# A change to a kernel

A Trainium2 kernel in Tile. Each change is traced through the code before it is run; then its result is given, and at the end why.

## The inputs

From the reference program:

~~~python
D_MODEL = 1024
BATCH = 1
SEQ = 128
DEPTH = 2
DEC_BATCH = 1
DEC_SEQ = 512
PAST_LEN = 128
GRID_W = 64
N_EVEN = (DEPTH + 1) // 2
N_ODD = DEPTH // 2
EPS = 1e-6
ROPE_BASE = 10000.0
Q_BLOCK = 128
F32 = jnp.float32
MLA_HEADS = 8
MLA_NOPE = 64
MLA_ROPE = 32
MLA_QK = MLA_NOPE + MLA_ROPE
MLA_V = 64
Q_LORA = 384
KV_LORA = 256
GDN_HEADS = 8
GDN_DK = 64
GDN_DV = 64
GDN_CONV = 3
GDN_CHUNK = 64
MLSTM_HEADS = 8
MLSTM_DK = 64
MLSTM_DV = 128
MLSTM_CHUNK = 64
D_FF = -(-8 * D_MODEL // (3 * 256)) * 256
EVEN_SIZES = (Q_LORA, KV_LORA, MLA_ROPE, GDN_HEADS * GDN_DK, GDN_HEADS * GDN_DK,
              GDN_HEADS * GDN_DV, GDN_HEADS * GDN_DV, 2 * GDN_HEADS, 2 * GDN_HEADS)
EVEN_IN = sum(EVEN_SIZES)
EVEN_MIX = MLA_HEADS * MLA_V + GDN_HEADS * GDN_DV
GDN_CONV_CH = GDN_HEADS * (2 * GDN_DK + GDN_DV)
ODD_SIZES = (MLSTM_HEADS * MLSTM_DK, MLSTM_HEADS * MLSTM_DK, MLSTM_HEADS * MLSTM_DV,
             MLSTM_HEADS * MLSTM_DV, 4 * MLSTM_HEADS)
~~~

The reference program's inputs, by name, type and shape:

~~~text
x_prompt: float32 [1, 128, 1024]
x_sample: float32 [1, 512, 1024]
c: float32 [1, 1024]
c_ctx: float32 [1024]
cache_mla_ckv: float32 [1, 1, 128, 256]
cache_mla_krope: float32 [1, 1, 128, 32]
state_gdn: float32 [1, 1, 2, 8, 64, 64]
state_mlstm_C: float32 [1, 1, 2, 8, 64, 128]
state_mlstm_n: float32 [1, 1, 2, 8, 64]
state_mlstm_m: float32 [1, 1, 2, 8]
norm_mix: float32 [2, 1024]
norm_ffn: float32 [2, 1024]
w_ada: float32 [2, 1024, 6144]
b_ada: float32 [2, 6144]
w_ffn_in: float32 [2, 1024, 5632]
w_ffn_out: float32 [2, 2816, 1024]
w_even_in: float32 [1, 1024, 2752]
w_even_out: float32 [1, 1024, 1024]
mla_q_a_norm: float32 [1, 384]
mla_kv_a_norm: float32 [1, 256]
w_mla_uq: float32 [1, 384, 768]
w_mla_ukv: float32 [1, 256, 1024]
mla_q_norm: float32 [1, 96]
mla_k_norm: float32 [1, 96]
gdn_conv: float32 [1, 3, 1536]
gdn_a_log: float32 [1, 2, 8]
gdn_dt_bias: float32 [1, 2, 8]
gdn_out_norm: float32 [1, 64]
w_odd_in: float32 [1, 1024, 3104]
w_odd_out: float32 [1, 1024, 1024]
mlstm_gate_bias: float32 [1, 4, 8]
mlstm_out_norm: float32 [1, 1024]
~~~

## The kernel

This version passes the check below. Parts that the changes do not touch are left out, as marked.

~~~python
from contextlib import ExitStack
import numpy as np
import concourse.bass as bass
import concourse.tile as tile
from concourse import mybir
F32 = mybir.dt.float32
F32R = mybir.dt.float32r
AF = mybir.ActivationFunctionType
ALU = mybir.AluOpType
AX = mybir.AxisListType
PSUM = bass.MemoryType.PSUM
DRAM = bass.MemoryType.DRAM
P = 128
DM = 1024
KD = 8
TS = 512
TP = 128
T = TS + TP
NT = 5
DFF = 2816
NF = 22
EPS = 1e-6
BIG = 1e30
# ... lines 24 to 30 stand in the diff
PARAM_COLS = {}
def _consts():
    p = np.arange(P)
    s, t = p[:, None], p[None, :]
    same = (s // 64) == (t // 64)
    t64 = np.arange(64)[None, :]
    p64 = (p % 64)[:, None]
    rows = np.arange(TS) // 64
    cols = np.arange(TS) % 64
# ... lines 40 to 46 left out
    sn = np.sin(ang).reshape(4, P, 2, 2, 8).copy()
    sn[:, :, :, 0] *= -1
    sin[:, 1:5] = sn.reshape(4, P, 32).transpose(1, 0, 2)
    groups = {
# ... lines 51 to 55 left out
        "conste": [
            ("mf", same & (s <= t)),
            ("mb", same & (s >= t)),
            ("ms", same),
            ("ch0", (s < 64) & (t >= 0)),
            ("ch1", (s >= 64) & (t >= 0)),
# ... lines 62 to 80 left out
    for gn, parts in groups.items():
        off = 0
        for n, a in parts:
            CONST_COLS[n] = (gn, off, a.shape[1])
            off += a.shape[1]
        r[gn] = np.concatenate([a.astype(np.float32) for _, a in parts], axis=1)
# ... lines 87 to 94 left out
def _prep(inp):
# ... lines 96 to 112 left out
    parts = [
        ("nmix", np.concatenate([_fm(g["norm_mix"][l]) for l in range(2)], 1)),
# ... lines 115 to 130 left out
    for n, a in parts:
        PARAM_COLS[n] = (off, a.shape[1])
        off += a.shape[1]
    d["params"] = np.concatenate(parts and [a for _, a in parts], axis=1)
# ... lines 135 to 138 left out
    cq, ckv, kr, gq, gk, gv, gz, ga, gb = np.split(we, np.cumsum([384, 256, 32, 512, 512, 512, 512, 16])[:], axis=1)
    sl = lambda a: a.reshape(DM, 2, 8)[:, :, SLOT].reshape(DM, 16)
    small = np.concatenate([kr, sl(ga), sl(gb), np.zeros((DM, 64), f)], axis=1)
# ... lines 142 to 147 left out
    q, k, v, o, gates = np.split(wo, np.cumsum([512, 512, 1024, 1024]), axis=1)
    gates = np.concatenate([gates, np.zeros((DM, 96), f)], axis=1)
# ... lines 150 to 171 left out
def _finish(r):
    y = r["yT"].reshape(P, KD, T).transpose(1, 0, 2).reshape(DM, T)
    ys = np.ascontiguousarray(y[:, :TS].T)[None]
    yp = np.ascontiguousarray(y[:, TS:].T)[None]
# ... lines 176 to 182 left out
class K:
    def __init__(s, nc, tc, I, O, es, dbg=None):
# ... lines 185 to 190 left out
        s.ps = s.pool("ps", 1, space=PSUM)
        s.pa = s.ps.tile([P, 512], F32, name="pa", tag="pa", bufs=1)
        s.plan, s.parts, s.gen = [], [], None
# ... lines 194 to 198 left out
    def pool(s, name, bufs, es=None, **kw):
        if s.flip and "space" not in kw:
            kw["side"] = "left" if kw.get("side") == "right" else "right"
        if "space" not in kw or kw["space"] == PSUM:
            kw.setdefault("reuse_waits", "tile")
        return (es or s.es).enter_context(s.tc.tile_pool(name=name, bufs=bufs, **kw))
    def load_consts(s, gn, pool):
        t = s.groups[gn] = pool.tile(list(s.I[gn].shape), F32, name=gn)
        s.nc.sync.dma_start(t, s.I[gn])
    def c(s, n):
        gn, o, w = CONST_COLS[n]
        return s.groups[gn][:, o:o + w]
    def p(s, n):
        o, w = PARAM_COLS[n]
        return s.params[:, o:o + w]
# ... lines 214 to 216 left out
    def mm(s):
        return s.ps.tile([P, 2, 512], F32, name=s.nm("mm"), tag="mm", bufs=2)
    def p1(s):
        return s.ps.tile([P, 512], F32, name=s.nm("p1"), tag="p1", bufs=3)
    def bank(s):
        s.turn = (s.turn + 1) % 5
        return (s.mm()[:, 0] if s.turn % 2 else s.p1())[:, :320]
    def t(s, pool, shape, tag, bufs, dt=F32):
        return pool.tile(shape, dt, name=s.nm(tag), tag=tag, bufs=bufs)
# ... lines 226 to 230 left out
    def cut(s, raw, hi, lo):
        s.nc.scalar.copy(hi, raw)
        s.nc.vector.tensor_sub(lo, raw, hi.bitcast(F32))
    def plain(s, key, src, shape):
        raw = s.t(s.w, shape, "wr", WR)
        s.nc.sync.dma_start(raw, src)
        yield 2
        hi, lo = s.slot(shape), s.slot(shape)
        s.cut(raw, hi, lo)
        s.parts.append((2, key, hi, lo))
    def quads(s, key, src):
        nc = s.nc
        raw = [s.t(s.w, [P, KD, P], "wr", WR) for _ in range(2)]
# ... lines 244 to 247 left out
        def comb(x, y, op, eng):
            o = tmp()
            eng.tensor_tensor(o, x, y, op=op)
            return o
        s1 = comb(a21, a22, ALU.add, nc.vector)
        s2 = comb(s1, a11, ALU.subtract, nc.gpsimd)
        s3 = comb(a11, a21, ALU.subtract, nc.gpsimd)
        s4 = comb(a12, s2, ALU.subtract, nc.gpsimd)
        for x in (a11, s1, s2, a12, s3, s4, a22):
            yield 1
# ... lines 258 to 266 stand in the diff
                s.gen = s.quads(key, src) if key[0] == "fs" else s.plain(key, src, shape)
                s.need = next(s.gen)
            if sum(p[0] for p in s.parts) + s.need > WS:
                return
            s.need = next(s.gen, None)
            if s.need is None:
                s.gen = None
    def wload(s, key):
        s.feed()
        _, k, hi, lo = s.parts.pop(0)
        assert k == key, (k, key)
        return hi, lo
    def prod(s, out, wh, wl, op, nk, n):
        for k in range(nk):
            for q, (a, p) in enumerate(((wh, 0), (wh, 1), (wl, 0))):
                s.nc.tensor.matmul(out, a[:, k, :], op(k, n, p), start=(k == 0 and q == 0), stop=(k == nk - 1 and q == 2))
    def lin(s, key, op, nk):
        wh, wl = s.wload(key)
        ps = s.mm()
        for k in range(nk):
            for q, (a, p) in enumerate(((wh, 0), (wh, 1), (wl, 0))):
# ... lines 288 to 293 stand in the diff
        for n, i in jobs:
            o = s.bank()
            s.prod(o, *ws[i], op, nk, n)
            evac(i, n, o)
            if hooks and (n, i) in hooks:
                hooks[n, i]()
    def rms(s, xs, nfeat, pool, tags=(("acc", 1), ("sq", 2))):
        nc = s.nc
        acc = s.t(pool, [P, T], *tags[0])
        for i, x in enumerate(xs):
            if i == 0:
                nc.scalar.activation(acc, x, AF.Square)
            else:
                sq = s.t(pool, [P, T], *tags[1])
                nc.scalar.activation(sq, x, AF.Square)
                nc.vector.tensor_add(acc, acc, sq)
        ps = s.p1()
        for j in range(NT):
            nc.tensor.matmul(ps[:, j:j + 1], acc[:, j * P:(j + 1) * P], s.c("ones")[:, 0:1], start=True, stop=True)
        ms = s.t(pool, [P, NT], "ms", 2)
        nc.vector.tensor_scalar(ms, ps[:, :NT], 1.0 / nfeat, EPS, op0=ALU.mult, op1=ALU.add)
        r = s.t(pool, [P, NT], "rs", 2)
        nc.gpsimd.tensor_tensor(r, ms, s.c("mhalf")[:, :NT], op=ALU.pow)
        return r
    def rb(s, r, pool, tag=("dg", 1)):
        nc = s.nc
        dg = s.t(pool, [P, NT, P], *tag)
        nc.vector.tensor_tensor(dg, s.c("ident").unsqueeze(1).to_broadcast([P, NT, P]),
                                r.unsqueeze(2).to_broadcast([P, NT, P]), op=ALU.mult)
        rb = s.mm()
        nc.tensor.matmul(rb[:, 0, :512], s.c("ones"), dg[:, 0:4, :], start=True, stop=True)
        nc.tensor.matmul(rb[:, 1, :128], s.c("ones"), dg[:, 4, :], start=True, stop=True)
        return rb
    def norm_mod(s, xs, sw, sh, hi, lo, pool, own=False):
        nc = s.nc
        rb = s.rb(s.rms(xs, DM, pool), pool, ("sq", 2) if own else ("dg", 1))
        for k in range(KD):
            t = xs[k] if own else s.t(pool, [P, T], "nt", 2)
            for i, (a, b) in enumerate(((0, TS), (TS, T))):
                nc.vector.scalar_tensor_tensor(t[:, a:b], in0=xs[k][:, a:b], scalar=sw[:, k, i:i + 1],
                                               in1=rb[:, i, :b - a], op0=ALU.mult, op1=ALU.mult)
            for i, (a, b) in enumerate(((0, TS), (TS, T))):
                nc.scalar.activation(hi[:, k, a:b], t[:, a:b], AF.Identity, bias=sh[:, k, i:i + 1])
                nc.vector.scalar_tensor_tensor(lo[:, k, a:b], in0=t[:, a:b], scalar=sh[:, k, i:i + 1],
                                               in1=hi[:, k, a:b].bitcast(F32), op0=ALU.add, op1=ALU.subtract)
    def split(s, full, hi, lo):
        s.nc.scalar.copy(hi, full)
        s.nc.vector.tensor_sub(lo, full, hi.bitcast(F32))
    def ada_init(s):
        nc = s.nc
        cs = s.t(s.base, [P, KD, 32], "cond", 1)
        nc.sync.dma_start(cs, s.I["cond"])
        s.cs = cs
        nc.scalar.activation(s.cs, cs, AF.Silu)
        s.ada = [s.t(s.base, [P, 48, 2], f"ada{l}", 1) for l in range(2)]
# ... lines 349 to 361 stand in the diff
                nc.sync.dma_start(w.rearrange("p (j n) -> p j n", j=2),
# ... lines 363 to 368 stand in the diff
                                 start=(k == 0), stop=(k == KD - 1))
            if k < KD - 1:
# ... lines 371 to 377 stand in the diff
            for j in range(2):
                k0 = j * 8 + b * 4 if b < 2 else b * 8 + j * 4
                ba = s.p("bada")[:, l * 48 + k0:l * 48 + k0 + 4].rearrange("p (g i) -> p g i", i=2)
                nc.vector.tensor_tensor(
                    s.ada[l][:, k0:k0 + 4, :].rearrange("p (g i) r -> p g i r", i=2),
                    tr[:, 2 * j:2 * j + 2], ba.unsqueeze(3).to_broadcast([P, 2, 2, 2]), op=ALU.add)
    def vec(s, l, j):
        return s.ada[l][:, j * 8:(j + 1) * 8, :]
    def scale_w(s, l, j, w):
        r = s.t(s.base, [P, 8, 2], f"sw{l}_{j}", 1)
        s.nc.vector.scalar_tensor_tensor(r, in0=s.vec(l, j), scalar=1.0, in1=w.unsqueeze(2).to_broadcast([P, 8, 2]),
                                         op0=ALU.add, op1=ALU.mult)
        return r
# ... lines 391 to 394 left out
    def tail(s, keys, op, nk, X, gate, norm=None):
        G = 3 if norm else 0
        for o, key in enumerate(keys[:KD - G]):
            ps = s.lin(key, op, nk)
            for n in range(2):
                s.resid(X[:, o, :], ps[:, n], gate, o, n)
                if norm:
                    norm.sq(o, n)
        if not norm:
            return
        def evac(i, n, ps):
            s.resid(X[:, KD - G + i, :], ps, gate, KD - G + i, n)
            norm.sq(KD - G + i, n)
        s.halves(keys[KD - G:], op, nk, evac, {(1, 0): lambda: norm.stats(0), (1, 1): lambda: norm.apply(0)})
    def ffn(s, l, X, norm, ef, nxt=None):
# ... lines 410 to 413 left out
        with ExitStack() as es:
            g2 = s.vec(l, 5)
# ... lines 416 to 422 left out
            def up(f):
                h_, l_ = s.t(ap, [P, T], "ah", 7, F32R), s.t(ap, [P, T], "al", 7, F32R)
                s.split(vs.pop(f), h_, l_)
                ah.append(h_)
                al.append(l_)
# ... lines 428 to 435 left out
            def block(f):
# ... lines 437 to 440 left out
                add = lambda eng, o, x, y: eng.tensor_tensor(o, x, y, op=ALU.add)
                def mul(b):
                    out = s.bank()
                    s.prod(out, *s.wload(key), lambda k, n, p: norm.F[b][:, p, k, :], 4, 0)
                    return out
                p1, p5, u1, u2, c22, c21 = (tmp(x) for x in ("p1", "p5", "u1", "u2", "c22", "c21"))
                nc.scalar.copy(p1, mul("B11"))
                nc.scalar.copy(p5, mul("T1"))
                add(nc.vector, u1, mul("T2"), p1)
                add(nc.vector, a0, mul("B21"), p1)
# ... lines 451 to 460 left out
            for (f0, nf) in FFG:
# ... lines 462 to 465 left out
                for f in range(1 if f0 == 0 else f0, f0 + nf):
# ... lines 467 to 469 left out
                    if f not in vs:
                        pg = s.lin(("fi", l, f, 0), op, KD)
                        nc.scalar.activation(n2(val(f)), pg[:, :, :320], AF.Silu)
# ... lines 473 to 482 left out
def operand(hi, lo):
    return lambda k, n, p: (hi, lo)[p][:, k, 320 * n:320 * n + 320]
HALF = {0: ((0, 0, 320),), 1: ((0, 320, TS), (1, TS, T))}
class Norm:
# ... lines 487 to 490 left out
    def init(s, pool):
        s.hi = s.k.t(pool, [P, KD, T], "hi", 1, F32R)
        s.lo = s.k.t(pool, [P, KD, T], "lo", 1, F32R)
        s.op = operand(s.hi, s.lo)
    def sq(s, o, n):
# ... lines 496 to 504 left out
    def stats(s, n):
        k, nc = s.k, s.k.nc
        ps = k.p1()
        for j, a in enumerate((0, 128, 192)):
            nc.tensor.matmul(ps[:, j:j + 1], s.acc[n][:, a:a + P], k.c("ones")[:, 0:1], start=True, stop=True)
        ms = k.t(s.b, [P, 3], "nms", 2)
        nc.vector.tensor_scalar(ms, ps[:, :3], 1.0 / DM, EPS, op0=ALU.mult, op1=ALU.add)
        s.r = k.t(s.b, [P, 3], "nrs", 2)
        nc.gpsimd.tensor_tensor(s.r, ms, k.c("mhalf")[:, :3], op=ALU.pow)
    def apply(s, n):
# ... lines 515 to 520 left out
        rb = k.p1()
        nc.tensor.matmul(rb[:, :320], k.c("ones"), dg, start=True, stop=True)
        s.rb = rb
        s.put(n)
    def scaled(s, o, n):
        k = s.k
        t = k.t(s.b, [P, 320], "nsq", 2)
        for i, a, b in HALF[n]:
            k.nc.vector.scalar_tensor_tensor(t[:, a - 320 * n:b - 320 * n], in0=s.X[:, o, a:b], scalar=s.sw[:, o, i:i + 1],
                                             in1=s.rb[:, a - 320 * n:b - 320 * n], op0=ALU.mult, op1=ALU.mult)
        return t
    def put(s, n):
        nc = s.k.nc
        for o in range(KD):
            t = s.scaled(o, n)
            for i, a, b in HALF[n]:
                tt = t[:, a - 320 * n:b - 320 * n]
                nc.scalar.activation(s.hi[:, o, a:b], tt, AF.Identity, bias=s.sh[:, o, i:i + 1])
                nc.vector.scalar_tensor_tensor(s.lo[:, o, a:b], in0=tt, scalar=s.sh[:, o, i:i + 1],
                                               in1=s.hi[:, o, a:b].bitcast(F32), op0=ALU.add, op1=ALU.subtract)
class NormF(Norm):
# ... lines 542 to 544 left out
    def op(s, k, n, p):
        i, j = k // 4, k % 4
        return s.b12[j][:, p] if (i, n) == (0, 1) else s.F[f"B{i + 1}{n + 1}"][:, p, j, :]
    def put(s, n):
        k, nc = s.k, s.k.nc
        def full(o, b_):
            t = s.scaled(o, n)
# ... lines 552 to 554 left out
        if n == 0:
            for o in range(KD):
                full(o, s.b0[:, o, :])
                F = s.F["B11" if o < 4 else "B21"]
                k.split(s.b0[:, o, :], F[:, 0, o % 4, :], F[:, 1, o % 4, :])
# ... lines 560 to 562 left out
        for j in range(4):
            b = pair()
            full(j, b[:, 0])
            s.b12.append(k.t(s.ap, [P, T], "al", 7, F32R).rearrange("p (i t) -> p i t", i=2))
            k.split(b[:, 0], s.b12[j][:, 0], s.b12[j][:, 1])
            full(j + 4, b[:, 1])
            k.split(b[:, 1], s.F["B22"][:, 0, j, :], s.F["B22"][:, 1, j, :])
            u, v = pair(), pair()
            tt = nc.gpsimd.tensor_tensor
            tt(u[:, 0], b[:, 0], s.b0[:, j, :], op=ALU.subtract)
            tt(u[:, 1], b[:, 1], u[:, 0], op=ALU.subtract)
            tt(v[:, 0], b[:, 1], b[:, 0], op=ALU.subtract)
            tt(v[:, 1], s.b0[:, j + 4, :], u[:, 1], op=ALU.subtract)
            for x, nm in ((u[:, 0], "T1"), (u[:, 1], "T2"), (v[:, 0], "T3"), (v[:, 1], "T4")):
                k.split(x, s.F[nm][:, 0, j, :], s.F[nm][:, 1, j, :])
EVEN_ORDER = [0] + list(range(6, 14)) + [1, 2, 3, 4, 5] + list(range(14, 22)) + ["uq", "ukv"]
def plan(I):
    r = []
    for u in EVEN_ORDER:
# ... lines 582 to 585 left out
        else:
            r.append((("even", u), I["w_even"][u], [P, KD, P]))
# ... lines 588 to 598 left out
def body(nc, tc, I, O, dbg=None):
    with ExitStack() as es:
# ... lines 601 to 606 left out
        def nxt():
            return Norm(s, X, s.scale_w(1, 1, s.p("nmix")[:, 8:16]), s.vec(1, 0), s.pool("oh", 1, x1, side="right"), s.pool("ow", 1, xw, side="right"))
# ... lines 609 to 613 left out
def even_mixer(s):
# ... lines 615 to 621 left out
    with ExitStack() as es:
# ... lines 623 to 626 left out
        EGL = s.t(bp, [P, 2, 2, NT, 4], "EGL", 1)
        rq = s.t(bp, [P, NT, 8], "rq", 1)
        g = s.t(bp, [P, 2, NT, 8], "g", 1)
        gc = s.t(bp, [P, 2, NT, 8], "gc", 1)
        b2 = s.t(bp, [P, 2, NT, 8], "b2", 1)
        Bp = s.pool("ebg", 1, es)
        Bg = [s.t(Bp, [P, 32, 64], f"B{i}", 1) for i in range(3)]
        eh = es.enter_context(ExitStack())
        hp = s.pool("eh", 1, eh, side="right")
        hi = s.t(hp, [P, KD, T], "hi", 1, F32R)
# ... lines 637 to 653 stand in the diff
            for n in ("qnr", "knr"):
                cw = s.t(bp, [P, 6, 32], "cw" + n, 1)
                sw = s.t(bp, [P, 6, 2, 2, 8], "sw" + n, 1)
                w = s.p(n)
                nc.gpsimd.tensor_tensor(cw, cosv, w.unsqueeze(1).to_broadcast([P, 6, 32]), op=ALU.mult)
                wv = w.rearrange("p (a b i) -> p a b i", a=2, b=2)
# ... lines 660 to 672 stand in the diff
        sh4 = [P, 2, NT, 8]
        v4 = lambda a: a.rearrange("p t (d s) -> p d t s", d=2)
        pb = lambda n: s.p(n).rearrange("p (d s) -> p d s", d=2).unsqueeze(2).to_broadcast(sh4)
        fl = lambda a: a.rearrange("p d t s -> p (d t s)")
        f2 = lambda a: a.rearrange("p t s -> p (t s)")
        with ExitStack() as ec:
            cp = s.pool("ec", 1, ec)
            pads = [s.t(cp, [P, 643], f"pad{i}", 1) for i in range(2)]
            for p_ in pads:
                nc.gpsimd.memset(p_[:, 0:1], 0.0)
                nc.gpsimd.memset(p_[:, 513:514], 0.0)
                nc.gpsimd.memset(p_[:, 642:643], 0.0)
# ... lines 685 to 691 stand in the diff
            nc.vector.tensor_copy(sm, pt[:, :320].rearrange("p (t k) -> p t k", t=NT))
            nc.sync.dma_start(O["nkr"], sm[:, 4, 0:32])
            x = s.t(cp, sh4, "gx", 1)
            nc.vector.tensor_tensor(x, v4(sm[:, :, 32:48]), pb("dtb"), op=ALU.add)
            sp = softplus(s, cp, x, sh4)
            nA = s.t(cp, [P, 2, 8], "nA", 1)
            nc.scalar.activation(nA, s.p("alog").rearrange("p (d s) -> p d s", d=2), AF.Exp)
            nc.vector.tensor_scalar_mul(nA, nA, -1.0)
            nc.vector.tensor_tensor(g, sp, nA.unsqueeze(2).to_broadcast(sh4), op=ALU.mult)
# ... lines 701 to 733 stand in the diff
                for j in (1, 2):
                    nc.vector.scalar_tensor_tensor(y, in0=pad[:, j:j + 641], scalar=cw[:, ch * 3 + j:ch * 3 + j + 1],
                                                   in1=y, op0=ALU.mult, op1=ALU.add)
                th = s.t(cp, [P, 641], "th", 1)
                nc.scalar.activation(th, y, AF.Tanh, scale=0.5)
# ... lines 739 to 742 left out
                for a0, b0, o0 in ((0, TS, 0), (513, 641, TS)):
                    nc.vector.scalar_tensor_tensor(dst[:, o0:o0 + b0 - a0], in0=th[:, a0:b0], scalar=1.0,
                                                   in1=y[:, a0:b0], op0=ALU.add, op1=ALU.mult)
                if kind != "v":
                    sq = s.t(cp, [P, 641], "th", 1)[:, :T]
                    nc.scalar.activation(sq, dst, AF.Square)
                def post():
                    if kind != "v":
                        if b == 0:
                            pS[kind] = s.p1()
                        pv = pS[kind][:, :40].rearrange("p (t a b) -> p t a b", t=NT, a=2)
                        for t in range(NT):
                            nc.tensor.matmul(pv[:, t, :, b], sq[:, t * P:(t + 1) * P], c("sel"), start=True, stop=True)
                    if kind == "q":
                        return
                    fac = (ed if kind == "k" else vm).rearrange("p d t (a b) -> p d t a b", a=2)[..., b]
                    pt = [s.p1(), s.p1()]
                    o = s.t(cp, [P, NT, 2, 2, 64], "vk", 2)
                    for t in range(NT):
                        nc.tensor.transpose(pt[t // 4][:, (t % 4) * P:(t % 4) * P + P], dst[:, t * P:(t + 1) * P], c("ident"))
                    for d in range(2):
                        nc.vector.tensor_tensor(o[:, 0:4, d], pt[0].rearrange("p (t a e) -> p t a e", t=4, a=2),
                                                fac[:, d, 0:4].unsqueeze(3).to_broadcast([P, 4, 2, 64]), op=ALU.mult)
                    nc.vector.tensor_tensor(o[:, 4], pt[1][:, :P].rearrange("p (a e) -> p a e", a=2).unsqueeze(1).to_broadcast([P, 2, 2, 64]),
# ... lines 767 to 772 left out
            def chunk(t, d_):
                kq = [s.p1(), s.p1()]
# ... lines 775 to 781 left out
                for d in range(2):
# ... lines 783 to 785 left out
                    pG = s.p1()
                    nc.tensor.matmul(pG, c("ms"), Gr.rearrange("p s t -> p (s t)"), start=True, stop=True)
                    D = s.t(d_, e8, "D", 2)
                    nc.vector.tensor_tensor(D, pG.rearrange("p (s t) -> p s t", s=8), gc[:, d, t, :].unsqueeze(2).to_broadcast(e8), op=ALU.subtract)
                    E1 = s.t(d_, e8, "E1", 2)
                    nc.scalar.activation(E1, D, AF.Relu, scale=-1.0)
                    nc.scalar.activation(E1, E1, AF.Exp, scale=-1.0)
                    if d == 0:
                        nc.scalar.activation(D, D, AF.Relu)
                        nc.scalar.activation(D, D, AF.Exp, scale=-1.0)
# ... lines 796 to 798 left out
                    mb = s.t(d_, e8, "mb", 1)
                    nc.gpsimd.tensor_tensor(mb, b2[:, d, t, :].unsqueeze(2).to_broadcast(e8), c("ml64").unsqueeze(1).to_broadcast(e8), op=ALU.mult)
                    nc.vector.tensor_tensor(mb, mb, E2, op=ALU.mult)
# ... lines 802 to 804 left out
                    for a in range(2):
                        nc.vector.tensor_tensor(sl(em)[:, a], kqv[a][:, :, 0, :], sl(em)[:, a], op=ALU.mult)
                        nc.vector.tensor_tensor(sl(bd)[:, a], kqv[a][:, :, 1, :], sl(mb)[:, a], op=ALU.mult)
# ... lines 808 to 812 left out
            def k_done():
# ... lines 814 to 817 left out
                nc.vector.tensor_tensor(K3[:, 0, 0], b2[:, 0], egc[:, 0], op=ALU.mult)
                nc.vector.tensor_copy(K3[:, 0, 1], egc[:, 1])
# ... lines 820 to 826 left out
            def latent(u, x):
                ps = col(u)
                nc.scalar.copy(x.rearrange("p (n c) -> p n c", n=2), ps[:, :, :320])
            def normed(xs, r, wn):
                rb = s.rb(r, cp, ("th", 1))
                for k, x in enumerate(xs):
                    for i, (a, b) in enumerate(((0, TS), (TS, T))):
                        nc.vector.scalar_tensor_tensor(x[:, a:b], in0=x[:, a:b], scalar=s.p(wn)[:, k:k + 1],
                                                       in1=rb[:, i, :b - a], op0=ALU.mult, op1=ALU.mult)
# ... lines 836 to 841 left out
                nc.sync.dma_start(gzd[u], o)
            xx = s.t(xp, [P, 5, T], "xx", 1)
            xq, xk = [xx[:, k, :] for k in range(3)], [xx[:, 3 + k, :] for k in range(2)]
            ltags = (("y", 2), ("th", 1))
# ... lines 846 to 851 stand in the diff
                    k_done()
                post = nxt
            with ExitStack() as e1:
                d_ = s.pool("ed1", 1, e1, side="right")
# ... lines 856 to 864 left out
                rq_ = s.rms(xq, 384, cp, ltags)
# ... lines 866 to 870 left out
            rk_ = s.rms(xk, 256, cp, ltags)
# ... lines 872 to 874 left out
            for k in range(2):
                nc.sync.dma_start(O["nckv"][:, k, :], xk[k][:, TS:])
# ... lines 877 to 900 left out
        def delta():
# ... lines 902 to 904 left out
            for i, t in enumerate((4, 1, 2, 0, 3)):
                o, sq = free[2 * (i % 2):2 * (i % 2) + 2]
                for hf in range(2):
                    r = slice(64 * hf, 64 * hf + 64)
                    sf, sb = (2 * t + hf, 7 - 2 * t - hf) if t < 4 else (8 + hf, 9 - hf)
                    nc.vector.tensor_add(o[r], US[sf][r], US[sb][r])
                nc.scalar.activation(sq, o, AF.Square)
                red = s.t(fp, [P, 8], "red", 2)
                nc.vector.tensor_reduce(out=red, in_=sq.rearrange("p (s d) -> p s d", s=8), axis=AX.X, op=ALU.add)
# ... lines 914 to 918 left out
                nc.vector.tensor_tensor(sq.rearrange("p (b a d) -> p a b d", a=2, b=4), o.rearrange("p (a b d) -> p a b d", a=2, b=4),
# ... lines 920 to 923 left out
                def post(t=t, on=sq):
                    tok = slice(t * P, t * P + P)
                    pt = s.p1()
                    for b in range(4):
                        nc.tensor.transpose(pt[:, b * P:(b + 1) * P], on[:, b * P:(b + 1) * P], c("ident"))
                    for b in range(4):
                        nc.vector.scalar_tensor_tensor(z[b][:, tok], in0=pt[:, b * P:(b + 1) * P], scalar=won, in1=z[b][:, tok],
# ... lines 931 to 933 left out
        def rest():
            yield from steps
            yield from delta()
        with ExitStack() as em:
            expand = mla_expand(s, s.pool("ma", 1, em, side="right"), xq, xk, tabs, sm, qTd, kTd, vt)
            with ExitStack() as ez:
                run(solved(s, s.pool("ez", 1, ez), X01, X2, Bg, put), expand, 0, 1)
            ev.close()
            fp = s.pool("eo", 1, es)
            f2 = s.t(fp, [P, NT, 8], "f2", 1)
            nc.vector.tensor_tensor(f2, rq, rq, op=ALU.mult)
# ... lines 945 to 957 stand in the diff
        nc.sync.dma_start(X, I["xT"])
        ox = ExitStack()
        op = s.pool("eop", 1, ox, side="right")
        hi = s.t(op, [P, KD, T], "hi", 1, F32R)
        lo = s.t(op, [P, KD, T], "lo", 1, F32R)
        for b in range(4):
            n5 = lambda x: x.rearrange("p (t k) -> p t k", t=NT)
            s.split(At[:, :, b * P:(b + 1) * P], n5(hi[:, b, :]), n5(lo[:, b, :]))
        for b in range(4):
            s.split(z[b], hi[:, 4 + b, :], lo[:, 4 + b, :])
        es.close()
        e0 = ExitStack()
        s.flip = False
        norm = NormF(s, X, s.scale_w(0, 4, s.p("nffn")[:, 0:8]), s.vec(0, 3), s.pool("f0", 1, e0, side="right"),
                     s.pool("fw0", 1, e0, side="right"))
# ... lines 973 to 983 stand in the diff
    nc = s.nc
    n = int(np.prod(shape[1:]))
    fl = x.rearrange("p d t s -> p (d t s)") if len(shape) == 4 else x
    T_ = lambda tag: s.t(pool, [P, n], tag, 1)
    z, w, u, q = T_("spz"), T_("spw"), T_("spu"), T_("spq")
    nc.vector.scalar_tensor_tensor(z, in0=fl, scalar=-1.0, in1=fl, op0=ALU.mult, op1=ALU.min)
    nc.scalar.activation(z, z, AF.Exp)
# ... lines 991 to 998 left out
    nc.vector.tensor_scalar(z, fl, 0.0, None, op0=ALU.max)
    nc.vector.scalar_tensor_tensor(z, in0=q, scalar=2.0, in1=z, op0=ALU.mult, op1=ALU.add)
    return z.rearrange("p (d t s) -> p d t s", d=shape[1], t=shape[2]) if len(shape) == 4 else z
def solve(s, pool, Bg):
# ... lines 1003 to 1018 left out
    for j in range(31):
# ... lines 1020 to 1023 left out
        last = nc.gpsimd.tensor_tensor(X2[:, j + 1:, :m], X2[:, j + 1:, :m], tv, op=ALU.subtract)
    for j in range(31):
# ... lines 1026 to 1029 left out
        nc.vector.tensor_tensor(X[:, :, j + 1:, :m], X[:, :, j + 1:, :m], tv, op=ALU.subtract)
    return X, X2, last
def solved(s, pool, X, X2, Bg, put):
# ... lines 1033 to 1036 left out
    nc.vector.tensor_tensor(X, X, low.unsqueeze(1).to_broadcast([P, 2, 32, 32]), op=ALU.mult)
    Rs = [X[:, 0], X[:, 1], X2]
    for g in (0, 1, 2):
# ... lines 1040 to 1045 left out
        Zp = s.mm()
# ... lines 1047 to 1057 left out
        Fp = s.mm()
        Fv = Fp.rearrange("p a (n c) -> p (a n) c", c=32)
        for n0, n1, d in ranges:
# ... lines 1061 to 1070 left out
            for hf in range(2):
                if d == 0:
                    r = slice(64 * hf, 64 * hf + 32)
                    nc.scalar.copy(TT[r, n0:n1, 32:64], Fv[r, n0:n1, :])
                else:
                    r = slice(64 * hf + 32, 64 * hf + 64)
                    nc.scalar.copy(TT[r, n0:n1, 0:32], Fv[r, n0:n1, :])
# ... lines 1078 to 1081 left out
def scan(s, pool, qk, SM, EGL, scr, US):
# ... lines 1083 to 1088 left out
    for st in order:
# ... lines 1090 to 1094 left out
        first = st in (0, 8)
# ... lines 1096 to 1106 left out
        if not last:
            Sn = s.t(pool, [P, 2, 4, 64], f"S{seq}", 2)
            if not zero:
                for d, t, hf in dirs:
                    nc.gpsimd.tensor_tensor(Sn[:, d], St[:, d], EGL[:, hf, d, t, :].unsqueeze(2).to_broadcast([P, 4, 64]), op=ALU.mult)
        for g in range(2):
# ... lines 1113 to 1116 left out
            A = s.mm()
# ... lines 1118 to 1120 left out
            if not zero:
# ... lines 1122 to 1129 left out
                nc.vector.tensor_tensor(gv(r), gj, gv(r), op=ALU.subtract)
# ... lines 1131 to 1143 left out
            if not last:
# ... lines 1145 to 1151 left out
                for d, _, hf in dirs:
# ... lines 1153 to 1172 left out
def mla_expand(s, ap, xq, xk, tabs, sm, qTd, kTd, vt):
    nc, I, O, c = s.nc, s.I, s.O, s.c
    later = []
    def parts(xs, extra):
        nk = len(xs)
        hi = s.t(ap, [P, nk, T + extra], "mhi", 1, F32R)
        lo = s.t(ap, [P, nk, T + extra], "mlo", 1, F32R)
        for k in range(nk):
            s.split(xs[k], hi[:, k, extra:], lo[:, k, extra:])
        return hi, lo
    def tokmm(hi, lo, t, ws, nk, n):
        ps = [s.p1(), s.p1()]
        for k in range(nk):
            for i, (a, j) in enumerate(((hi, 0), (lo, 0), (hi, 1))):
# ... lines 1187 to 1190 left out
    def emit_T(src, t, dst, wi):
        st = s.t(ap, [96, 8, P], "st", 2)
        for g in range(2):
            pt = s.p1()
            for h in range(4):
                nc.tensor.transpose(pt[:96, h * P:(h + 1) * P], src[:, 4 * g + h, :], c("ident"))
            nc.scalar.mul(st[:, 4 * g:4 * g + 4, :], pt[:96].rearrange("p (h k) -> p h k", h=4), s.p("wqk")[:96, wi:wi + 1])
        nc.sync.dma_start(dst[:, :, t, :], st)
    def after(*x):
        later.append(x)
        if len(later) > 2:
            emit_T(*later.pop(0))
    mh = lambda n: c("mhalf")[:, :n]
    hi, lo = parts(xq, 0)
    ws = [s.wload(("uq", k)) for k in range(3)]
    cw, sw = tabs["qnr"]
    for t in range(NT):
        ps = tokmm(hi, lo, t, ws, 3, 384)
        qt = s.t(ap, [P, 8, 96], "qkt", 3)
        for h in range(2):
            nc.scalar.copy(qt[:, 4 * h:4 * h + 4, :].rearrange("p h d -> p (h d)"), ps[h][:, :384])
        sq = s.t(ap, [P, 8, 96], "msq", 1)
        nc.scalar.activation(sq, qt, AF.Square)
        red = s.t(ap, [P, 8], "redq", 2)
        nc.vector.tensor_reduce(out=red, in_=sq, axis=AX.X, op=ALU.add)
# ... lines 1216 to 1218 left out
        nc.vector.tensor_tensor(qt, qt, r.unsqueeze(2).to_broadcast([P, 8, 96]), op=ALU.mult)
# ... lines 1220 to 1248 left out
    hi, lo = parts(xk, P)
    s.split(cc, hi[:, :, :P], lo[:, :, :P])
    ws = [s.wload(("ukv", k)) for k in range(2)]
    for t in range(6):
        pk, pv = tokmm(hi, lo, t, ws, 2, 512)
        kt = s.t(ap, [P, 8, 96], "qkt", 3)
        nc.scalar.copy(kt[:, :, 0:64], pk.rearrange("p (h d) -> p h d", h=8))
        nc.scalar.copy(vt[:, t, :], pv)
        sq = s.t(ap, [P, 8, 96], "msq", 1)
        nc.scalar.activation(sq[:, :, :64], kt[:, :, 0:64], AF.Square)
        red = s.t(ap, [P, 8], "redq", 2)
        nc.vector.tensor_reduce(out=red, in_=sq[:, :, :64], axis=AX.X, op=ALU.add)
# ... lines 1261 to 1272 left out
def mla_heads(s, hp, qTd, kTd, vt, At):
# ... lines 1274 to 1280 left out
    def turn(b, ts):
        pt = s.p1()
        for i, t in enumerate(ts):
            nc.tensor.transpose(pt[:, i * P:(i + 1) * P], At[:, t, b * P:(b + 1) * P], c("ident"))
        n = len(ts)
        nc.scalar.copy(At[:, ts[0]:ts[0] + n, b * P:(b + 1) * P], pt[:, :n * P].rearrange("p (t k) -> p t k", t=n))
    for g in range(2):
# ... lines 1288 to 1290 left out
        s3 = s.p1().rearrange("p (h k) -> p h k", h=4)
# ... lines 1292 to 1296 left out
        nc.vector.tensor_tensor(p_, s3, mx.unsqueeze(2).to_broadcast(e4), op=ALU.subtract)
        nc.scalar.activation(p_, p_, AF.Exp, scale=scale)
# ... lines 1299 to 1301 left out
        pt = s.p1()
        for h in range(4):
            nc.tensor.transpose(pt[:, h * P:(h + 1) * P], p_[:, h, :], c("ident"))
        pT = s.t(hp, [P, 5, P], "pT", 3)
        nc.scalar.copy(pT[:, :4, :], pt.rearrange("p (h k) -> p h k", h=4))
# ... lines 1307 to 1314 left out
    for h in range(8):
# ... lines 1316 to 1320 left out
        sx = (s.p1() if h % 2 or s.steps else s.pa).rearrange("p (t k) -> p t k", t=4)
# ... lines 1322 to 1325 left out
        for t in range(4):
            sa = s.mm()[:, 0] if (4 * h + t) % 3 == 2 else s.p1()
# ... lines 1328 to 1332 left out
            for i, (src, a0, b0) in enumerate(((sx[:, t, :], 512, 640), (sa, 0, 512))):
                nc.scalar.activation(p_[:, a0:b0], src, AF.Exp, bias=mx, scale=scale, accum_out=sum_[:, i, t:t + 1])
# ... lines 1335 to 1338 left out
            nc.scalar.copy(pT[:, 4, :], sx[:, t, :])
            nc.scalar.copy(pT[:, 0:4, :], sa.rearrange("p (j q) -> p j q", j=4))
# ... lines 1341 to 1351 left out
def odd_mixer(s, X, norm, x1, xw):
# ... lines 1353 to 1356 left out
    fl = lambda a: a.rearrange("p d t s -> p (d t s)")
# ... lines 1358 to 1361 left out
    with ExitStack() as es:
# ... lines 1363 to 1367 left out
        xs = {}
        def col(u):
            return s.lin(("odd", u), norm.op, KD)
        with ExitStack() as ec:
# ... lines 1372 to 1375 left out
            def evac(i, n, ps):
                r = slice(n * 320, n * 320 + 320)
                if i == 0:
                    nc.scalar.copy(gT[:, r], ps[:32])
# ... lines 1380 to 1386 left out
            W = [[Wa[:, t, d] for d in range(2)] for t in range(NT)]
            ws, en, mp, ml = (s.t(bp, sh4, n, 1) for n in ("ws", "en", "mp", "ml"))
# ... lines 1389 to 1403 left out
            def gates0():
                pt = s.p1()
                for t in range(NT):
                    nc.tensor.transpose(pt[:, t * 32:t * 32 + 32], gT[:, t * P:(t + 1) * P], c("ident")[:32, :32])
                nc.vector.tensor_tensor(gt, pt[:, :160].rearrange("p (t k) -> p t k", t=NT),
# ... lines 1409 to 1414 left out
            def gates1():
                lf = g["lf"]
                pb = s.p1()
                nc.tensor.matmul(pb[:, 0:40], c("uf"), lf[:, 0], start=True, stop=True)
                nc.tensor.matmul(pb[:, 40:80], c("ub"), lf[:, 1], start=True, stop=True)
                nc.tensor.matmul(pb[:, 80:160], c("ones"), fl(lf), start=True, stop=True)
                nc.vector.tensor_copy(fl(b), pb[:, :80])
                nc.vector.tensor_copy(fl(tot), pb[:, 80:160])
                nc.vector.tensor_tensor(cc, v4(gt[:, :, 0:16]), b, op=ALU.subtract)
            def gates2():
                pr = s.p1()
# ... lines 1426 to 1433 left out
            def gates3():
                pm = s.p1()
# ... lines 1436 to 1438 left out
                nc.vector.tensor_copy(fl(cm), pm[:, :80])
                nc.vector.tensor_copy(fl(cl), pm[:, 80:160])
# ... lines 1441 to 1457 left out
                nc.vector.tensor_tensor(ea, mp, M, op=ALU.subtract)
                nc.scalar.activation(ea, ea, AF.Exp)
            def gates4():
                pw = s.p1()
                for i, src in enumerate((cm[:, 0], cm[:, 1], ea[:, 0], ea[:, 1])):
# ... lines 1463 to 1469 left out
                nc.vector.tensor_tensor(en, b, cm, op=ALU.add)
                nc.scalar.activation(en, en, AF.Exp, scale=-1.0)
                nc.vector.tensor_tensor(ws, cc, ml, op=ALU.subtract)
                nc.scalar.activation(ws, ws, AF.Exp)
                dec = s.t(cp, sh4, "dec", 1)
                nc.vector.tensor_tensor(dec, mp, ml, op=ALU.subtract)
                nc.scalar.activation(dec, dec, AF.Exp)
# ... lines 1477 to 1479 left out
            def weights(t):
                for d in range(2):
                    e = W[t][d]
                    nc.vector.tensor_tensor(e, e, c("bigf" if d == 0 else "bigb").unsqueeze(1).to_broadcast(e8), op=ALU.add)
                    nc.vector.tensor_tensor(e, cc[:, d, t, :].unsqueeze(2).to_broadcast(e8), e, op=ALU.subtract)
                    nc.scalar.activation(e, e, AF.Exp)
            def scores(t):
                tok = slice(t * P, t * P + P)
                kq = s.mm()
# ... lines 1489 to 1495 left out
                pt = s.p1()
                for b_ in range(4):
                    nc.tensor.transpose(pt[:, b_ * P:(b_ + 1) * P], kF[b_][:, tok], c("ident"))
                nc.scalar.copy(kt[:, t], pt.rearrange("p (h e) -> p h e", h=8))
# ... lines 1500 to 1511 left out
            def v_post(h, vF):
                pt = s.mm().rearrange("p n c -> p (n c)")
# ... lines 1514 to 1592 left out
        def final(t):
            h_, sq = W[t]
# ... lines 1595 to 1673 left out
~~~

## The check

Each version is built for the chip and then run in the instruction-level simulator with its race detector on. The run must end, and the outputs must be finite and agree with the reference within bounds. A version can fail by a data race, a semaphore race, a deadlock, NaN or inf, wrong values, a read of memory that it has not written, or a refusal by the build. The simulator fills memory that was never written with NaN and refuses most reads of bytes that still belong to an earlier tile. Tile gives a tile its slot at its first write; tiles of one tag take their slots in the order in which the code first writes them, while other ready work may be reordered; a deadlock over slots is found when the kernel is built.

## Change 1, to the kernel above

~~~diff
--- before.py
+++ after.py
@@ -24,7 +24,7 @@
 H = 8
 WR = 3
 WS = 6
-ADA_EVEN = 80
+ADA = 4
 FFG = [(0, 6), (6, 6), (12, 5), (17, 5)]
 FPLAIN = 2
 CONST_COLS = {}
@@ -258,9 +258,11 @@
             w = s.slot([P, 2, 4, P])
             s.cut(x, w[:, 0], w[:, 1])
             s.parts.append((1, key, w[:, 0], w[:, 1]))
-    def feed(s):
+    def feed(s, ahead=True):
         while True:
             if s.gen is None:
+                if not ahead and len(s.parts) == WR:
+                    return
                 if not s.plan or (s.plan[0][0][0] == "fs" and s.sp is None):
                     return
                 key, src, shape = s.plan.pop(0)
@@ -288,6 +290,11 @@
                 for n in range(2):
                     s.nc.tensor.matmul(ps[:, n, :320], a[:, k, :], op(k, n, p), start=(k == 0 and q == 0), stop=(k == nk - 1 and q == 2))
         return ps
+    def part(s, w, ps, op, ks):
+        for k in ks:
+            for q, (a, p) in enumerate(((w[0], 0), (w[0], 1), (w[1], 0))):
+                for n in range(2):
+                    s.nc.tensor.matmul(ps[n][:, :320], a[:, k, :], op(k, n, p), start=(k == 0 and q == 0), stop=(k == KD - 1 and q == 2))
     def halves(s, keys, op, nk, evac, hooks=None):
         ws = [s.wload(k) for k in keys]
         jobs = [(n, i) for n in range(2) for i in range(len(keys))]
@@ -349,13 +356,12 @@
         s.sw = {}
     def ada_start(s):
         s.steps = [(l, b, k) for l in range(2) for b in range(6) for k in range(KD)]
-        pass
-    def ada_step(s, n=1):
+        s.loads, s.aw, s.done = list(s.steps), [], []
+    def ada_load(s, n):
         nc = s.nc
-        for _ in range(n):
-            if not s.steps:
-                return
-            l, b, k = s.steps.pop(0)
+        while s.loads and n:
+            n -= 1
+            l, b, k = s.loads.pop(0)
             w = s.t(*s.wa)
             src = s.I["w_ada"][l, k]
             if b < 2:
@@ -363,6 +369,16 @@
                                   src[:, :2048].rearrange("p (j n) -> p j n", j=2)[:, :, b * 512:(b + 1) * 512])
             else:
                 nc.sync.dma_start(w, src[:, b * 1024:(b + 1) * 1024])
+            s.aw.append(w)
+    def ada_step(s, n=1):
+        nc = s.nc
+        for _ in range(n):
+            if not s.steps:
+                return
+            if not s.aw:
+                s.ada_load(1)
+            l, b, k = s.steps.pop(0)
+            w = s.aw.pop(0)
             ps = s.pa
             for g in range(4):
                 nc.tensor.matmul(ps[32 * g:32 * g + 32, :256], s.cs[:, k, :], w[:, g * 256:(g + 1) * 256],
@@ -371,7 +387,17 @@
                 continue
             sb = s.t(s.base, [P, 256], "asb", 1)
             nc.vector.tensor_copy(sb, ps[:, :256])
-            pt = s.pa
+            s.done.append((l, b, sb))
+    def ada_more(s):
+        if s.aw:
+            s.ada_done()
+            s.ada_step(1)
+        s.ada_load(2 - len(s.aw))
+    def ada_done(s):
+        nc = s.nc
+        while s.done:
+            l, b, sb = s.done.pop(0)
+            pt = s.p1()
             for i in range(2):
                 nc.tensor.transpose(pt[:, i * P:(i + 1) * P], sb[:, i * P:(i + 1) * P], s.c("ident"))
             tr = pt[:, :256].rearrange("p (i g s) -> p g i s", i=2, g=4)[:, :, :, 0:2]
@@ -637,17 +663,45 @@
         lo = s.t(hp, [P, KD, T], "lo", 1, F32R)
         op_ = operand(hi, lo)
         with ExitStack() as en:
-            s.wa = s.pool("wa", 1, en), [P, 1024], "wa", 5
+            s.wa = s.pool("wa", 1, en), [P, 1024], "wa", 8
             np_ = s.pool("en", 1, en)
             xs = []
             for k in range(KD):
                 x = s.t(np_, [P, T], f"x{k}", 1)
                 nc.sync.dma_start(x, I["xT"][:, k, :])
                 xs.append(x)
+            s.ada_load(8)
+            s.feed(False)
+            s.ada_load(8)
             s.load_consts("conste", bp)
             s.load_consts("rot", np_)
-            s.ada_step(16)
-            s.feed()
+            rb = s.rb(s.rms(xs, DM, np_), np_, ("sq", 2))
+            def scaled(k0, k1):
+                for x in xs[k0:k1]:
+                    for i, (a, b) in enumerate(((0, TS), (TS, T))):
+                        nc.vector.tensor_tensor(x[:, a:b], x[:, a:b], rb[:, i, :b - a], op=ALU.mult)
+            scaled(0, 4)
+            s.ada_step(8)
+            s.ada_done()
+            swm, shm = s.t(np_, [P, 8, 2], "swm", 1), s.vec(0, 0)
+            def modulated(k0, k1):
+                nc.vector.scalar_tensor_tensor(swm[:, k0:k1], in0=s.vec(0, 1)[:, k0:k1], scalar=1.0,
+                                               in1=s.p("nmix")[:, k0:k1].unsqueeze(2).to_broadcast([P, k1 - k0, 2]), op0=ALU.add, op1=ALU.mult)
+                for k in range(k0, k1):
+                    eng = nc.gpsimd if k % 2 else nc.vector
+                    for i, (a, b) in enumerate(((0, TS), (TS, T))):
+                        eng.tensor_scalar(xs[k][:, a:b], xs[k][:, a:b], swm[:, k, i:i + 1], shm[:, k, i:i + 1], op0=ALU.mult, op1=ALU.add)
+                    s.split(xs[k], hi[:, k, :], lo[:, k, :])
+            modulated(0, 4)
+            scaled(4, 8)
+            first = {}
+            for u in EVEN_ORDER[:3]:
+                m = s.mm() if len(first) < 2 else None
+                first[u] = s.wload(("even", u)), [m[:, 0], m[:, 1]] if m is not None else [s.p1(), s.p1()]
+                s.part(*first[u], op_, range(4))
+                s.ada_step(4)
+                s.ada_done()
+            modulated(4, 8)
             tabs = {}
             cosv = c("cos").rearrange("p (t k) -> p t k", t=6)
             sinv = c("sin").rearrange("p (t a b i) -> p t a b i", t=6, a=2, b=2)
@@ -660,13 +714,16 @@
                 for b in range(2):
                     nc.gpsimd.tensor_tensor(sw[:, :, :, b, :], sinv[:, :, :, b, :], wv[:, :, 1 - b, :].unsqueeze(1).to_broadcast([P, 6, 2, 8]), op=ALU.mult)
                 tabs[n] = (cw, sw)
-            s.norm_mod(xs, s.scale_w(0, 1, s.p("nmix")[:, 0:8]), s.vec(0, 0), hi, lo, np_, own=True)
         s.wa = s.w, [P, 1024], "wr", WR
         xp = s.pool("emx", 1, es)
         ev = es.enter_context(ExitStack())
         vp = s.pool("evx", 1, ev)
         def col(u):
-            s.ada_step(4 if u else 0)
+            if u in first:
+                s.part(*first[u], op_, range(4, KD))
+                return first[u][1]
+            s.ada_done()
+            s.ada_step(ADA)
             return s.lin(("even", u), op_, KD)
         def put(kind, t, d, src):
             nc.sync.dma_start(scr[:, t, d, kind, :], src)
@@ -685,7 +742,8 @@
             nc.gpsimd.memset(Bg[2][:, 16:32, :], 0.0)
             ps = col(0)
             smT = s.t(cp, [P, 641], "y", 2)[:64, :T]
-            nc.scalar.copy(smT.rearrange("p (n c) -> p n c", n=2), ps[:64, :, :320])
+            for n in range(2):
+                nc.scalar.copy(smT[:, n * 320:n * 320 + 320], ps[n][:64, :320])
             pt = s.p1()
             for t in range(NT):
                 nc.tensor.transpose(pt[:, t * 64:t * 64 + 64], smT[:, t * P:(t + 1) * P], c("ident")[:64, :64])
@@ -701,33 +759,36 @@
             bt = s.t(cp, sh4, "bt", 1)
             nc.scalar.activation(bt, v4(sm[:, :, 48:64]), AF.Tanh, scale=0.5)
             nc.vector.tensor_scalar(bt, bt, 1.0, 0.5, op0=ALU.add, op1=ALU.mult)
-            pg = s.p1()
-            nc.tensor.matmul(pg[:, 0:40], c("mf"), g[:, 0], start=True, stop=True)
-            nc.tensor.matmul(pg[:, 40:80], c("mb"), g[:, 1], start=True, stop=True)
-            nc.tensor.matmul(pg[:, 80:160], c("ms"), fl(g), start=True, stop=True)
-            nc.tensor.matmul(pg[:, 160:240], c("ch0"), fl(g), start=True, stop=True)
-            nc.tensor.matmul(pg[:, 240:320], c("ch1"), fl(g), start=True, stop=True)
-            nc.vector.tensor_copy(fl(gc), pg[:, 0:80])
             K3 = s.t(cp, [P, 3, 2, NT, 8], "K3", 1)
             egc = K3[:, 2]
-            nc.scalar.activation(fl(egc), pg[:, 0:80], AF.Exp)
             ed = s.t(cp, sh4, "ed", 1)
-            nc.vector.tensor_tensor(fl(ed), pg[:, 80:160], fl(gc), op=ALU.subtract)
-            nc.scalar.activation(ed, ed, AF.Exp)
-            eA = s.t(cp, [P, 20, 2, 4], "eA", 1)
-            nc.scalar.activation(eA.rearrange("p x a b -> p (x a b)"), pg[:, 160:320], AF.Exp)
-            EGf = EGL.rearrange("p c d t b -> p (c d t) b")
-            for a in range(2):
-                nc.vector.tensor_copy(EGf[64 * a:64 * a + 64], eA[64 * a:64 * a + 64, :, a, :])
+            def decays():
+                pg = s.p1()
+                nc.tensor.matmul(pg[:, 0:40], c("mf"), g[:, 0], start=True, stop=True)
+                nc.tensor.matmul(pg[:, 40:80], c("mb"), g[:, 1], start=True, stop=True)
+                nc.tensor.matmul(pg[:, 80:160], c("ms"), fl(g), start=True, stop=True)
+                nc.tensor.matmul(pg[:, 160:240], c("ch0"), fl(g), start=True, stop=True)
+                nc.tensor.matmul(pg[:, 240:320], c("ch1"), fl(g), start=True, stop=True)
+                nc.vector.tensor_copy(fl(gc), pg[:, 0:80])
+                nc.scalar.activation(fl(egc), pg[:, 0:80], AF.Exp)
+                nc.vector.tensor_tensor(fl(ed), pg[:, 80:160], fl(gc), op=ALU.subtract)
+                nc.scalar.activation(ed, ed, AF.Exp)
+                eA = s.t(cp, [P, 20, 2, 4], "eA", 1)
+                nc.scalar.activation(eA.rearrange("p x a b -> p (x a b)"), pg[:, 160:320], AF.Exp)
+                EGf = EGL.rearrange("p c d t b -> p (c d t) b")
+                for a in range(2):
+                    nc.vector.tensor_copy(EGf[64 * a:64 * a + 64], eA[64 * a:64 * a + 64, :, a, :])
             pS = {}
             def kqv_col(u):
                 ps = col(6 + u)
+                if u > 1:
+                    ps = ps[:, 0], ps[:, 1]
                 kind, b = ("k", "q", "v")[u // 4], u % 4
                 ch = {"k": 4, "q": 0, "v": 8}[kind] + b
                 pad = pads[u % 2]
-                nc.scalar.copy(pad[:, 1:321], ps[:, 0, :320])
-                nc.scalar.copy(pad[:, 321:513], ps[:, 1, 0:192])
-                nc.scalar.copy(pad[:, 514:642], ps[:, 1, 192:320])
+                nc.scalar.copy(pad[:, 1:321], ps[0][:, :320])
+                nc.scalar.copy(pad[:, 321:513], ps[1][:, 0:192])
+                nc.scalar.copy(pad[:, 514:642], ps[1][:, 192:320])
                 cw = s.p("conv")
                 y = s.t(cp, [P, 641], "y", 2)
                 nc.scalar.mul(y, pad[:, 0:641], cw[:, ch * 3:ch * 3 + 1])
@@ -846,6 +907,8 @@
             post = None
             for u in range(8):
                 nxt = kqv_col(u)
+                if u == 1:
+                    decays()
                 if post:
                     post()
                 if u == 4:
@@ -945,13 +1008,15 @@
             won = s.t(fp, [P, 1], "won", 1)
             nc.vector.tensor_scalar_mul(won, s.p("gon"), 0.5)
             steps = scan(s, s.pool("ef", 1, es), qk, SM, EGL, scr, US)
-            run(expand, steps, 1, 1)
+            run(expand, steps, 2, 1, s.ada_more)
         heads = mla_heads(s, s.pool("mh", 1, et, side="right"), qTd, kTd, vt, At)
         more = rest()
-        run(heads, more, 2, 1)
+        run(heads, more, 3, 2, s.ada_more)
         for _ in more:
             pass
-        s.ada_step(96)
+        while s.steps:
+            s.ada_step(4)
+            s.ada_done()
         et.close()
         s.xp = s.pool("x", 1, s.es, side="right")
         X = s.t(s.xp, [P, KD, T], "x", 1)
@@ -973,11 +1038,13 @@
         s.tail([("eout", o) for o in range(KD)], operand(hi, lo), KD, X, s.vec(0, 2), norm)
         ox.close()
     return X, norm, e0
-def run(a, b, na, nb):
+def run(a, b, na, nb, also=None):
     while True:
         for _ in range(na or 1):
             if next(a, None) is None:
                 return
+            if also:
+                also()
         for _ in range(nb):
             next(b, None)
 def softplus(s, pool, x, shape):
~~~

### Trace

1. The diff, hunk by hunk.
- `ADA_EVEN` becomes `ADA = 4`.
- `feed(ahead)` can stop at WR = 3 parts.
- `part` runs some of a product's k range into two banks.
- `ada_step` is split into `ada_load` (w tiles into `s.aw`), `ada_step` (matmuls into `s.pa`, copy into `asb`, entry in `s.done`), `ada_done` (transposes into a `p1` bank, adds into `s.ada`) and `ada_more`.
- Pool `wa` goes from 5 to 8 slots. The norm is done inline: `scaled`, `modulated`, and `first` for three units.
- `col` finishes the `first` units, otherwise drains and steps.
- The `smT` copy takes two banks. `decays` is delayed to u == 1. `kqv_col` indexes a pair.
- `run` gains `also`, with new ratios. The final `ada_step(96)` becomes `while s.steps:`.

2. PSUM slots in the new start: `pa` takes 1 bank, `mm` 2 x 2, `p1` 3, which is 8. `rb` takes an `mm` slot and its last reader is `scaled(4, 8)`, emitted before `first`. `EVEN_ORDER[:3]` is 0, 6, 7. Units 0 and 6 take both `mm` slots and unit 7 takes two `p1`. Could `ada_done` then starve? One `p1` remains, and the transposes and their adds release it. `pt` in the small column also needs one. `decays` runs after column 7 has been copied out. No cycle follows.

3. Accumulation in `part`: the first call has k 0..3 with `start` at k = 0, q = 0; the second has k 4..7 with `stop` at k = 7, q = 2. Each n has its own bank of an `mm` tile or its own `p1`, and `s.pa` and the transposes sit elsewhere. Could a `start` of another group clear the bits of an open one? The Trainium skill's PSUM page says it clears the whole bank in the written quadrants, and no other group shares these banks. This closes.

4. Which blocks of `s.ada` exist when `modulated` reads? Block b < 2 writes k0 = j*8 + b*4, so block 0 gives columns 0..3 and 8..11, and block 1 gives 4..7 and 12..15. `ada_step(8)` and `ada_done()` precede `modulated(0, 4)`, which reads `vec(0,0)[0:4]` and `vec(0,1)[0:4]`. In the loop, unit 0 steps 8..11 and unit 6 steps 12..15, after which `ada_done` publishes block 1. Unit 7 steps 16..19. `modulated(4, 8)` then reads written data.

5. Loads: 16 tiles over 8 `wa` slots. Loads 9 to 16 wait on the matmuls of steps 0 to 7, which depend on `s.cs` and the first eight tiles. Steps 16 to 19 find `s.aw` empty and each loads one. At the close of pool `wa` the list is empty, so no tile outlives it. Other ready work, such as the `conste` load, may be placed ahead of the waiting loads.

6. Weight slots: units 0, 6 and 7 stay live until `col` finishes them, while `feed` cuts 8 and 9. The body of `slot` is left out. Even with six slots, a cut of 8 waits for unit 0's second `part`, whose operands come from `modulated(4, 8)` on x and do not depend on the cut. `wr` has three slots, filled by raws 8, 9, 10, released by those cuts. No cycle is visible.

7. Operands: GpSimd `tensor_scalar` on x uses SBUF only. `scaled` reads PSUM on Vector with one PSUM input. `split` is Scalar and Vector on SBUF. `first[u][1]` is a list of two banks; u = 0 and 1 of `kqv_col` are units 6 and 7, and u > 1 is converted to the same form. `decays` writes `gc`, `egc`, `ed`, `EGL`; the first `post` for k follows it. These are legal.

8. `asb` has one slot. Can a second copy appear while `s.done` holds the first? `col` calls `ada_done` before `ada_step(4)`, and four steps cross at most one block end. `ada_more` drains before its step. So at most one entry is pending.

9. Is every entry of `s.done` drained? `ada_done` is a new name, so all its calls stand in the diff: the start section, `col`, `ada_more` under `if s.aw:`, and the final loop under `while s.steps:`. The producer is `s.done.append((l, b, sb))` at k = 7. The last of 96 steps is (1, 5, 7).

10. Count: the start takes 8 + 3*4 = 20 steps, leaving 76. `EVEN_ORDER` holds 1 + 8 + 5 + 8 = 22 units before "uq" and "ukv"; three return early through `first`, so 19 go through `s.ada_done(); s.ada_step(ADA)` if each unit uses `col` once (the calls for the gate units are left out). 19 * 4 = 76. The first such call takes steps 20..23, a middle one, the tenth, takes 56..59, and the last takes 92..95. That last call drains first, then appends (1, 5, sb), and no later `col` exists.

11. What follows it: `ada_more` finds `s.aw` empty, skips the drain, and `ada_load(2)` has no loads. At the end `while s.steps:` is false at once, so its `ada_done` does not run. Removed code had the transposes and adds inside the same step, so the last block was always published.

12. Does it matter if fewer units use `col`? Then `ada_more` consumes the rest. Its last step with one tile in `s.aw` also appends (1, 5, sb) after the drain, and the next call has `s.aw` empty, so the entry is again stranded. Only steps left over for the final loop would publish it, since that loop drains after every four steps. The yield counts of `mla_expand` and `mla_heads` are left out.

13. Who reads it? Block 5 has k0 = 5*8 + j*4, that is columns 40..47 of `s.ada[1]`, which is `vec(1, 5)`. `ffn` takes `g2 = s.vec(l, 5)`, the gate of the residual. For l = 1 no instruction has written those bytes. The tile `ada1` has its slot through other writes, so the build has an address for it, but these 16 floats per partition keep the never-written NaN.

14. Weighing: slots, banks and operand rules close on the printed lines. The stranded last block follows on every schedule from a count that lands exactly on 96. The first effect is the second layer's feed-forward gate reading columns 40..47 of `ada1` before any write, ahead of any NaN seen in an output. The forecast is a read of unwritten memory; the doubt is in the left-out column calls.

Verdict before the run: it reads memory that it has not written, or goes out of bounds (chance of passing: 8 in 100).

### Result

The version read memory that it had not written, or went out of bounds.

~~~text
RuntimeError: Attempt to read data for sbuf tensor ada13_75 (id: 10) accessed memory that's uninitialized
~~~

## Trying a fix

Steps 11 and 13 found this fault. The tensor `ada13_75` is likely the tile `ada1`, suffixed by the left-out `nm`; columns 40..47 are unwritten. A repair must drain `s.done` unconditionally after the final loop, even when `s.steps` is already empty.

~~~diff
--- before.py
+++ after.py
@@ -1018,4 +1018,5 @@
             s.ada_step(4)
             s.ada_done()
+        s.ada_done()
         et.close()
         s.xp = s.pool("x", 1, s.es, side="right")
~~~

The added drain writes the last block of `ada1` before `ffn` takes `vec(1, 5)`. It does nothing when the loop has already emptied `s.done`, and the drain inside the loop still frees the single `asb` slot. It needs one `p1` bank after the heads have ended, which their last readers release. The remaining risk is a race or wrong values that the early stop hid; nothing printed points to one. Chance of passing: 89 in 100.

The patched version passed the check.

The run confirms that the last block was queued and never published; it was not run on a chip. The patch cures the fault: the added drain changes what the program writes. The suffix in the tensor's name was read from the left-out `nm`, as the try says with "likely". The "must" of the try is too strict about the place: any drain after the step that queues the last block and before `ffn` reads it would do. With the counted 96 steps, taking `s.ada_done()` in `ada_more` out of its `if s.aw:` would be such a drain (not run).

## Why change 1 failed

The rule comes from the code: every entry of `s.done` needs an `ada_done` after the step that queues it and before the read of its columns. Before the change the transposes and adds stood inside the same step, so nothing could be left pending. By the code a chip would be harmed as well (not run): the layer-1 gate would hold whatever bytes lay there.

The trace in hindsight. The forecast was right. Steps 9 to 11 decided it, and their count holds: 8 + 3*4 = 20 steps at the start, 76 left, 22 column units less 3 gives 19, and 19*4 = 76.

Step 10 rested on left-out calls for the gate units, which it said; step 12 covers the case of fewer calls, except that steps left over for the final loop would have published the entry, as it says. Step 6 rested on the left-out body of `slot`. The result and the patched version together settle that an entry was stranded, and the patched version's pass settles that the slots of step 6 and the banks of step 2 do not deadlock at build. Step 14's doubt about column calls is settled only as far as the final loop not draining the entry.

To carry over. When a step is split into a producer that queues results and a separate drain, follow the last queued entry: check that some drain runs after the final producer call and before the result is read, on every path, and not only inside a loop whose condition that call has just made false.
